# A change to a kernel

A Trainium2 kernel in Tile. Each change is traced through the code before it is run; then its result is given, and at the end why.

## The inputs

From the reference program:

~~~python
D_MODEL = 1024
BATCH = 1
SEQ = 512
DEPTH = 2
CHUNK = 64
N_MIXERS = 2
EPS = 1e-6
RET_HEADS = 4
RET_QK_DIM = D_MODEL // RET_HEADS
RET_V_DIM = 2 * D_MODEL // RET_HEADS
RET_QK_WIDTH = RET_HEADS * RET_QK_DIM
RET_WIDTH = RET_HEADS * RET_V_DIM
ROPE_BASE = 10000.0
ATT_HEADS = 16
ATT_HEAD_DIM = 2 * D_MODEL // ATT_HEADS
ATT_WIDTH = ATT_HEADS * ATT_HEAD_DIM
LEFT_CHUNKS = 8
BAND = (LEFT_CHUNKS + 1) * CHUNK
MAX_REL = 2 * CHUNK
N_RET_LAYERS = (DEPTH + 1) // 2
N_ATT_LAYERS = DEPTH // 2
kernel_name = "hybrid_retention_chunked_attention_adaln"
_drawn_inputs = setup_inputs
def setup_inputs(seed: int = 0) -> dict:
    key = jax.random.key(seed)
    ks = jax.random.split(key, 16)
    D = D_MODEL
    x = jax.random.normal(ks[0], (BATCH, SEQ, D), jnp.float32)
    c = jax.random.normal(ks[1], (BATCH, D), jnp.float32)
    offsets = jax.random.randint(ks[2], (BATCH, 1), 0, 4096, dtype=jnp.int32)
    positions = offsets + jnp.arange(SEQ, dtype=jnp.int32)[None, :]
    norm_g = 1.0 + 0.1 * jax.random.normal(ks[3], (DEPTH, D), jnp.float32)
    ada_w = jax.random.normal(ks[4], (DEPTH, D, 3 * D), jnp.float32) * D ** -0.5
    ada_b = 0.02 * jax.random.normal(ks[5], (DEPTH, 3 * D), jnp.float32)
    ret_w_in = jax.random.normal(ks[6], (N_RET_LAYERS, D, 2 * RET_QK_WIDTH + 2 * RET_WIDTH), jnp.float32) * D ** -0.5
    ret_gn_g = 1.0 + 0.1 * jax.random.normal(ks[7], (N_RET_LAYERS, RET_WIDTH), jnp.float32)
    ret_w_out = jax.random.normal(ks[8], (N_RET_LAYERS, RET_WIDTH, D), jnp.float32) * RET_WIDTH ** -0.5
    att_w_in = jax.random.normal(ks[9], (N_ATT_LAYERS, D, 4 * ATT_WIDTH), jnp.float32) * D ** -0.5
    att_q_g = 1.0 + 0.1 * jax.random.normal(ks[10], (N_ATT_LAYERS, ATT_HEAD_DIM), jnp.float32)
    att_k_g = 1.0 + 0.1 * jax.random.normal(ks[11], (N_ATT_LAYERS, ATT_HEAD_DIM), jnp.float32)
    att_rel_bias = 0.5 * jax.random.normal(ks[12], (N_ATT_LAYERS, ATT_HEADS, 2 * MAX_REL + 1), jnp.float32)
    att_w_out = jax.random.normal(ks[13], (N_ATT_LAYERS, ATT_WIDTH, D), jnp.float32) * ATT_WIDTH ** -0.5
    return {"x": x, "c": c, "positions": positions, "norm_g": norm_g, "ada_w": ada_w,
            "ada_b": ada_b, "ret_w_in": ret_w_in, "ret_gn_g": ret_gn_g, "ret_w_out": ret_w_out,
            "att_w_in": att_w_in, "att_q_g": att_q_g, "att_k_g": att_k_g,
            "att_rel_bias": att_rel_bias, "att_w_out": att_w_out}
def setup_inputs(seed=0):
    import zlib
    import numpy as np
    out = dict(_drawn_inputs(seed))
    spreads = {}
    factors = {'att_q_g': 8.0, 'att_k_g': 8.0}
    for name, (base, spread) in spreads.items():
        noise = np.random.default_rng([zlib.crc32(name.encode()), seed]).standard_normal(out[name].shape)
        drawn = base * np.exp(spread * noise) if base else spread * noise
        out[name] = __import__('jax').numpy.asarray(drawn.astype(out[name].dtype))
    for name, factor in factors.items():
        out[name] = (out[name] * factor).astype(out[name].dtype)
    return out
~~~

## The kernel

This version passes the check below.

~~~python
import math
from contextlib import ExitStack, contextmanager
import numpy as np
import concourse.bass as bass
import concourse.tile as tile
from concourse import mybir
from concourse.masks import make_identity
from concourse._compat import with_exitstack
F32 = mybir.dt.float32
F32R = mybir.dt.float32r
I32 = mybir.dt.int32
AF = mybir.ActivationFunctionType
ALU = mybir.AluOpType
P = 128
S = 512
D = 1024
NT = S // P
NK = D // P
W2 = 2 * D
RH = 4
AH = 16
EPS = 1e-6
NEG = -1e30
MAGIC = 12582912.0
def _two_pi_parts():
    c1 = math.floor(2 * math.pi * 2**9) / 2**9
    r = 2 * math.pi - c1
    c2 = math.floor(r * 2**21) / 2**21
    return c1, c2, r - c2
def f32(ap):
    return ap.bitcast(F32)
@with_exitstack
def hybrid_trunk_kernel(
    ctx: ExitStack,
    tc: tile.TileContext,
    x: bass.AP,
    c_row: bass.AP,
    positions: bass.AP,
    norm_t: bass.AP,
    ada_t: bass.AP,
    ada_bt: bass.AP,
    ret_w_in: bass.AP,
    ret_gn_t: bass.AP,
    ret_w_out: bass.AP,
    att_w_in: bass.AP,
    att_qg_t: bass.AP,
    att_kg_t: bass.AP,
    att_bias: bass.AP,
    att_w_out: bass.AP,
    inv_freq: bass.AP,
    decay: bass.AP,
    out: bass.AP,
):
    nc = tc.nc
    PS = bass.MemoryType.PSUM
    cp = ctx.enter_context(tc.tile_pool(name="cp", bufs=1))
    hp = ctx.enter_context(tc.tile_pool(name="hp", bufs=1))
    wp = ctx.enter_context(tc.tile_pool(name="wp", bufs=2))
    np_ = ctx.enter_context(tc.tile_pool(name="np", bufs=4))
    sp = ctx.enter_context(tc.tile_pool(name="sp", bufs=4))
    pm = ctx.enter_context(tc.tile_pool(name="pm", bufs=4, space=PS))
    pa = ctx.enter_context(tc.tile_pool(name="pa", bufs=4, space=PS))
    ident = cp.tile([P, P], F32, name="ident")
    make_identity(nc, ident)
    cond = cp.tile([P, D], F32, name="cond")
    nc.scalar.dma_start(cond[0:1, :], c_row)
    xs = [cp.tile([P, D], F32, name=f"x_{t}") for t in range(NT)]
    for t in range(NT):
        nc.sync.dma_start(xs[t], x[t * P : (t + 1) * P, :])
    ng = cp.tile([P, 2, NK], F32, name="ng")
    nc.scalar.dma_start(ng, norm_t)
    bt = cp.tile([P, 2, 24], F32, name="bt")
    nc.scalar.dma_start(bt, ada_bt)
    gn = cp.tile([P, 16], F32, name="gn")
    nc.gpsimd.dma_start(gn, ret_gn_t)
    qg = cp.tile([P, 1], F32, name="qg")
    nc.gpsimd.dma_start(qg, att_qg_t)
    kg = cp.tile([P, 1], F32, name="kg")
    kq = cp.tile([P, 1], F32, name="kq")
    nc.gpsimd.dma_start(kg, att_kg_t)
    ones = cp.tile([P, P], F32, name="ones")
    nc.vector.memset(ones, 1.0)
    ones_r = cp.tile([P, P], F32R, name="ones_r")
    nc.vector.tensor_copy(ones_r, ones)
    mhalf = cp.tile([P, 32], F32, name="mhalf")
    nc.gpsimd.memset(mhalf, -0.5)
    tick = cp.tile([P, 8], F32, name="tick")
    nc.vector.memset(tick, 0.0)
    with tc.high_priority():
        nc.scalar.activation(tick, tick, AF.Silu)
    nc.scalar.activation(cond[0:1, :], cond[0:1, :], AF.Silu)
    hT = {}
    def new_h(layer):
        hT["h"] = hp.tile([P, NK, S], F32R, tag="hTh", name=f"hTh_{layer}")
        hT["l"] = hp.tile([P, NK, S], F32R, tag="hTl", name=f"hTl_{layer}")
    gm = cp.tile([P, 2, NK], F32, name="gm")
    gs = cp.tile([P, 2, NK], F32, name="gs")
    sh = cp.tile([P, 2, NK], F32, name="sh")
    gates = [cp.tile([P, D], F32, name=f"gate_{i}") for i in range(2)]
    dp = ctx.enter_context(tc.tile_pool(name="dp", bufs=1, space=bass.MemoryType.DRAM))
    rows_of = [dp.tile([1, D], F32, name=f"gate_row_{i}") for i in range(2)]
    @contextmanager
    def in_order():
        code = nc.cur_bb.bb.instructions
        known, last = len(code), {}
        for i in code:
            last[i.engine] = i
        yield
        assert code is nc.cur_bb.bb.instructions
        for i in code[known:]:
            before = last.get(i.engine)
            if before is not None:
                tc.add_manual_dep(
                    i, before.name,
                    mybir.DependencyInfo(mybir.DependencyClass.NoSync, mybir.DependencyReason.DATA),
                    reason="in_order",
                )
            last[i.engine] = i
    def rstd_of(ss, n, w):
        ms = sp.tile([P, w], F32, tag="ms", name="ms")
        nc.gpsimd.tensor_scalar(ms, ss, 1.0 / n, EPS, ALU.mult, ALU.add)
        rs = sp.tile([P, w], F32, tag="rs", name="rs")
        nc.gpsimd.tensor_tensor(rs, ms, mhalf[:, :w], ALU.pow)
        return rs
    bg = cp.tile([P, 2, NK], F32, name="bg")
    def ada_bias(layer):
        nc.vector.scalar_tensor_tensor(
            bg[:, layer], bt[:, layer, NK : 2 * NK], 1.0, ng[:, layer], ALU.add, ALU.mult
        )
    def ada_dot(raw, layer, block):
        kind, k = divmod(block, NK)
        out = (sh, gs, gm)[kind][:, layer, k : k + 1]
        start = bg[:, layer, k : k + 1] if kind == 1 else bt[:, layer, block : block + 1]
        scale = ng[:, layer, k : k + 1] if kind == 1 else 1.0
        return nc.vector.tensor_tensor_reduce(raw, raw, cond, scale, start, ALU.mult, ALU.add, out)
    def gate_out(layer):
        nc.sync.dma_start(rows_of[layer].rearrange("a (b p) -> (a p) b", p=P), gm[:, layer])
    def gate_in(layer):
        nc.sync.dma_start(gates[layer], rows_of[layer].broadcast_to([P, D]))
    def column_sums(blocks, name):
        n = len(blocks)
        ps = pa.tile([P, n, P], F32, tag="pa", name=name)
        for j, a in enumerate(blocks):
            nc.tensor.transpose(ps[:, j, :], a, ident)
        sums = sp.tile([P, n], F32, tag=f"sums{n}", name=f"sums_{name}")
        nc.vector.tensor_reduce(sums, ps, mybir.AxisListType.X, ALU.add)
        return sums
    def norm_rows(t, tag):
        xn, ss = [], sp.tile([P, 2], F32, tag="ss", name=f"ss_{tag}_{t}")
        for half in range(2):
            xh = np_.tile([P, 512], F32, tag="p", name=f"xn_{tag}_{t}_{half}", bufs=6)
            src = xs[t][:, half * 512 : (half + 1) * 512]
            nc.scalar.activation(xh, src, AF.Square, accum_out=ss[:, half : half + 1])
            xn.append(xh)
        rs = rstd_of_halves(ss, tag, t)
        for half in range(2):
            src = xs[t][:, half * 512 : (half + 1) * 512]
            nc.vector.tensor_scalar(xn[half], src, rs, None, ALU.mult)
        return xn
    def rstd_of_halves(ss, tag, t):
        ms = sp.tile([P, 2], F32, tag="s1", name=f"s1_{tag}_{t}")
        nc.vector.tensor_scalar(ms[:, 0:1], ss[:, 0:1], 1.0 / D, EPS, ALU.mult, ALU.add)
        if ss.shape[1] == 2:
            nc.vector.scalar_tensor_tensor(
                ms[:, 1:2], ss[:, 1:2], 1.0 / D, ms[:, 0:1], ALU.mult, ALU.add
            )
        rs = sp.tile([P, 1], F32, tag="rs", name="rs")
        nc.gpsimd.tensor_tensor(rs, ms[:, ss.shape[1] - 1 : ss.shape[1]], mhalf[:, 0:1], ALU.pow)
        return rs
    def norm_tile(layer, t):
        xn = norm_rows(t, layer)
        tsl = slice(t * P, (t + 1) * P)
        for half in range(2):
            ps = pa.tile([P, 4, P], F32, tag="pa", name=f"hp_{layer}_{t}_{half}")
            for k in range(4):
                nc.tensor.transpose(ps[:, k, :], xn[half][:, k * P : (k + 1) * P], ident)
            h = np_.tile([P, 4, P], F32, tag="nat", name=f"h_{layer}_{t}_{half}")
            for k in range(4):
                kt = half * 4 + k
                g1, s1 = gs[:, layer, kt : kt + 1], sh[:, layer, kt : kt + 1]
                if half == 0:
                    nc.vector.tensor_scalar(h[:, k, :], ps[:, k, :], g1, s1, ALU.mult, ALU.add)
                else:
                    nc.scalar.activation(h[:, k, :], ps[:, k, :], AF.Identity, bias=s1, scale=g1)
            ksl = slice(half * 4, half * 4 + 4)
            nc.scalar.activation(hT["h"][:, ksl, tsl], h, AF.Copy)
            nc.vector.tensor_tensor(hT["l"][:, ksl, tsl], h, f32(hT["h"][:, ksl, tsl]), ALU.subtract)
    def load(parts, name, width=512, scale=None, w=None, k0=0, k1=4):
        if w is None:
            w = (
                wp.tile([P, 4, 512], F32, tag="raw", name=f"raw_{name}"),
                wp.tile([P, 4, 512], F32R, tag="whi", name=f"whi_{name}"),
                wp.tile([P, 4, 512], F32R, tag="wlo", name=f"wlo_{name}"),
            )
        raw, hi, lo = w
        for dst, src in parts:
            nc.sync.dma_start(
                raw[:, k0:k1, dst], src[k0 * P : k1 * P].rearrange("(k p) n -> p k n", p=P)
            )
        raw, hi, lo = (a[:, k0:k1, :width] for a in w)
        if scale is not None:
            for k in range(k1 - k0):
                nc.gpsimd.tensor_tensor(raw[:, k, :], raw[:, k, :], scale, ALU.mult)
        nc.scalar.activation(hi, raw, AF.Copy)
        nc.vector.tensor_tensor(lo, raw, f32(hi), ALU.subtract)
        return w
    def nat_mm(ps, ah, al, tsl, w, kt0, first, last, ks=range(4)):
        _, wh, wl = w
        for k in ks:
            a_h, a_l = ah(kt0 + k)[:, tsl], al(kt0 + k)[:, tsl]
            nc.tensor.matmul(ps, a_h, wh[:, k, :], start=first and k == 0, stop=False)
            nc.tensor.matmul(ps, a_h, wl[:, k, :], start=False, stop=False)
            nc.tensor.matmul(ps, a_l, wh[:, k, :], start=False, stop=last and k == 3)
    def tr_mm(ps, csl, w, kt0, first, last, ks=range(4)):
        _, wh, wl = w
        for k in ks:
            h, l = hT["h"][:, kt0 + k, :], hT["l"][:, kt0 + k, :]
            nc.tensor.matmul(ps, wh[:, k, csl], h, start=first and k == 0, stop=False)
            nc.tensor.matmul(ps, wh[:, k, csl], l, start=False, stop=False)
            nc.tensor.matmul(ps, wl[:, k, csl], h, start=False, stop=last and k == 3)
    hh = lambda kt: hT["h"][:, kt, :]
    hl = lambda kt: hT["l"][:, kt, :]
    class Chunk:
        def __init__(self, name, w_in, cols, transposed, evac, pool=pm, tag="pm"):
            self.name, self.w_in, self.cols, self.evac = name, w_in, cols, evac
            self.transposed, self.pool, self.tag = transposed, pool, tag
            self.width = sum(d.stop - d.start for d, _ in cols)
            self.n = self.width // P if transposed else 4
            self.ps, self.ready = [], {}
        def load(self, half, ks=range(4), parts=None):
            rows = slice(half * 512, (half + 1) * 512)
            self.w = load(
                [(d, self.w_in[rows, c0 : c0 + d.stop - d.start]) for d, c0 in self.cols],
                f"{self.name}_{half}", self.width, w=self.w if ks[0] else parts,
                k0=ks[0], k1=ks[-1] + 1,
            )
        def fetch(self, half):
            (_, c0), = self.cols
            raw, hi, lo = (
                wp.tile([P, 4, 512], F32R if a != "raw" else F32, tag=a, name=f"{a}_{self.name}_{half}")
                for a in ("raw", "whi", "wlo")
            )
            src = self.w_in[half * 512 : half * 512 + 512, c0 : c0 + 512]
            nc.sync.dma_start(raw, src.rearrange("(k p) n -> p k n", p=P))
            return raw, hi, lo
        def cut(self, w):
            raw, hi, lo = w
            nc.scalar.activation(hi, raw, AF.Copy)
            nc.vector.tensor_tensor(lo, raw, f32(hi), ALU.subtract)
        def unit(self, half, u, ks=range(4)):
            if half == 0 and ks[0] == 0:
                self.ps.append(
                    self.pool.tile([P, 512], F32, tag=self.tag, name=f"pm_{self.name}_{u}")
                )
            sl = slice(u * P, (u + 1) * P)
            if self.transposed:
                tr_mm(self.ps[u], sl, self.w, half * 4, half == 0, half == 1, ks)
            else:
                nat_mm(self.ps[u], hh, hl, sl, self.w, half * 4, half == 0, half == 1, ks)
            if half == 1 and ks[-1] == 3:
                self.evac(u, self.ps[u])
        def units(self, halves=(0, 1), loaded=False):
            for half in halves:
                for u in range(self.n):
                    def one(half=half, u=u):
                        if half in self.ready:
                            self.w = self.ready[half]
                        elif u == 0 and not loaded:
                            self.load(half)
                        self.unit(half, u)
                    yield one
    now = [0]
    later = {}
    def at(u, fn, *args):
        later.setdefault(max(u, now[0]), []).append((fn, args))
    def go(units):
        for one in units:
            one()
            now[0] += 1
            for u in sorted(later):
                if u <= now[0]:
                    for fn, args in later.pop(u):
                        fn(*args)
    ALLC = slice(0, 512)
    def split(hi, lo, src):
        part = nc.scalar.activation(hi, src, AF.Copy)
        nc.vector.tensor_tensor(lo, src, f32(hi), ALU.subtract)
        return part
    def out_proj(name, w_out, row0, ys, gate, part=3, store=None, t_outer=False, done=None, rstd=None):
        ws = [None, None]
        def unit(half, t):
            csl = slice(half * 512, (half + 1) * 512)
            if ws[half] is None:
                ws[half] = load(
                    [(ALLC, w_out[row0 : row0 + 512, csl])], f"{name}_{half}",
                    scale=gate[:, csl] if part > 1 else None,
                )
            yh, yl = ys()
            pool, tag = (pm, "pm") if store is None or t < 2 else (pa, "pa")
            ps = pool.tile([P, 512], F32, tag=tag, name=f"po_{name}_{half}_{t}")
            nat_mm(ps, lambda k: yh[k], lambda k: yl[k], slice(t * P, (t + 1) * P), ws[half], 0, True, True)
            rs = 1.0 if rstd is None else rstd()[:, t : t + 1]
            acc = xs[t][:, csl]
            if part == 0:
                nc.scalar.activation(acc, ps, AF.Copy, scale=rs)
            elif rstd is None:
                nc.vector.tensor_tensor(acc, ps, acc, ALU.add)
            else:
                nc.vector.scalar_tensor_tensor(acc, ps, rs, acc, ALU.mult, ALU.add)
            if half == 1 and done is not None:
                done(t)
            if store is not None:
                nc.scalar.dma_start(store[t * P : (t + 1) * P, csl], xs[t][:, csl])
        order = [(h, t) for t in range(NT) for h in range(2)]
        if not t_outer:
            order.sort()
        for h, t in order:
            yield lambda h=h, t=t: unit(h, t)
    new_h(0)
    l0 = ExitStack()
    tp = l0.enter_context(tc.tile_pool(name="tp", bufs=1))
    cos = tp.tile([P, S], F32, name="cos")
    sin = tp.tile([P, S], F32, name="sin")
    tiny = tp.tile([P, 64], F32, name="tiny")
    ifr, hpi = tiny[:, 0:1], tiny[:, 1:2]
    def rope_tables():
        V = nc.vector
        posi = np_.tile([P, S], I32, tag="nat", name="posi")
        posf = np_.tile([P, S], F32, tag="nat", name="posf")
        ang = np_.tile([P, S], F32, tag="nat", name="ang")
        n1 = np_.tile([P, S], F32, tag="nat", name="n1")
        n2 = posf
        nc.gpsimd.dma_start(posi, positions.broadcast_to([P, S]))
        nc.gpsimd.dma_start(ifr, inv_freq)
        nc.gpsimd.memset(hpi, math.pi / 2)
        c1, c2, c3 = _two_pi_parts()
        step = 2.0**11
        yield
        yield V.tensor_copy(posf, posi)
        yield V.tensor_scalar(ang, posf, ifr, None, ALU.mult)
        yield V.tensor_scalar(n1, ang, 1.0 / (2 * math.pi * step), MAGIC, ALU.mult, ALU.add)
        yield V.tensor_scalar(n1, n1, MAGIC, None, ALU.subtract)
        for c in (c1, c2):
            yield V.scalar_tensor_tensor(ang, n1, -c * step, ang, ALU.mult, ALU.add)
        yield V.tensor_scalar(n2, ang, 1.0 / (2 * math.pi), MAGIC, ALU.mult, ALU.add)
        yield V.tensor_scalar(n2, n2, MAGIC, None, ALU.subtract)
        for c in (c1, c2, c3):
            yield V.scalar_tensor_tensor(ang, n2, -c, ang, ALU.mult, ALU.add)
        yield V.scalar_tensor_tensor(ang, n1, -c3 * step, ang, ALU.mult, ALU.add)
        pi = float(np.nextafter(np.float32(math.pi), np.float32(0)))
        V.tensor_scalar(ang, ang, pi, -pi, ALU.min, ALU.max)
        nc.scalar.activation(sin, ang, AF.Sin)
        V.scalar_tensor_tensor(n1, ang, -1.0, ang, ALU.mult, ALU.max)
        yield nc.scalar.activation(cos, n1, AF.Sin, bias=hpi, scale=-1.0)
    with tc.tile_pool(name="st", bufs=1) as st, in_order():
        xT = st.tile([P, NK, S], F32, name="xT")
        wv = [[wp.tile([P, 4, 512], F32R, tag=a, name=f"{a}_rv0_{z}") for a in ("whi", "wlo")] for z in range(2)]
        wq = [[st.tile([P, 4, 512], F32R, name=f"{a}_rqk0_{z}") for a in ("whi", "wlo")] for z in range(2)]
        rows = ada_t[0, : 2 * D].rearrange("(g q p) k -> q p g k", g=2, q=NK)
        qk_in = ret_w_in[:, : 2 * D].rearrange("k (g c) -> k g c", g=2)
        raw, rw, hs, pair = {}, {}, {}, [None]
        def loads(k):
            raw[k] = st.tile([P, 2, D], F32, tag="ada", name=f"ada_0_{k}", bufs=3)
            nc.sync.dma_start(raw[k], rows[k])
            if k % 2 == 0:
                pair[0] = wp.tile([P, 4, 512], F32, tag="raw", name=f"raw_first_{k}")
            rw[k] = pair[0][:, k % 2 * 2 : k % 2 * 2 + 2, :]
            ksl = slice(k * P, (k + 1) * P)
            nc.sync.dma_start(rw[k][:, 0, :], ret_w_in[ksl, 2 * D : 2 * D + 512])
            nc.sync.dma_start(
                rw[k][:, 1, :].rearrange("p (g c) -> p g c", g=2), qk_in[ksl, :, 0:256]
            )
        ss, rs, xn, hps = {}, {}, {}, {}
        def square(t, i, n, engine):
            if i == 0:
                ss[t] = sp.tile([P, n], F32, tag="ss" if n == 2 else "ss1", name=f"ss_0_{t}")
            w = D // n
            term = xT[:, 4 + t % 2 * 2 : 6 + t % 2 * 2, :].rearrange("p a b -> p (a b)")[:, i * w : (i + 1) * w]
            src, acc = xs[t][:, i * w : (i + 1) * w], ss[t][:, i : i + 1]
            if engine is nc.scalar:
                nc.scalar.activation(term, src, AF.Square, accum_out=acc)
            else:
                nc.vector.tensor_tensor_reduce(term, src, src, 1.0, 0.0, ALU.mult, ALU.add, acc)
        def rstd_rows(t):
            rs[t] = rstd_of_halves(ss[t], 0, t)
        def norm(t, half, engine=nc.vector):
            xh = np_.tile([P, 512], F32, tag="p", name=f"xn_0_{t}_{half}", bufs=6)
            src = xs[t][:, half * 512 : (half + 1) * 512]
            if engine is nc.vector:
                nc.vector.tensor_scalar(xh, src, rs[t], None, ALU.mult)
            else:
                nc.scalar.activation(xh, src, AF.Copy, scale=rs[t])
            xn[t, half] = xh
        def turn(t, half):
            ps = pa.tile([P, 4, P], F32, tag="pa", name=f"hp_0_{t}_{half}")
            for k in range(4):
                nc.tensor.transpose(ps[:, k, :], xn[t, half][:, k * P : (k + 1) * P], ident)
            hps[t, half] = ps
        def keep(t, half):
            nc.scalar.activation(
                xT[:, half * 4 : half * 4 + 4, t * P : (t + 1) * P], hps[t, half], AF.Copy
            )
        def warm(n):
            for _ in range(n):
                nc.tensor.matmul(
                    idle, ones_r, ones_r.unsqueeze(1).broadcast_to([P, 4, P]), start=True, stop=True
                )
        def scale_sum(k):
            ada_dot(raw[k][:, 1, :], 0, NK + k)
        def shift_sum(k):
            ada_dot(raw[k][:, 0, :], 0, k)
        def w_hi(k, q):
            nc.scalar.activation((wv, wq)[q][k // 4][0][:, k % 4, :], rw[k][:, q, :], AF.Copy)
        def w_lo(k, q):
            hi, lo = (a[:, k % 4, :] for a in (wv, wq)[q][k // 4])
            nc.vector.tensor_tensor(lo, rw[k][:, q, :], f32(hi), ALU.subtract)
        def h_hi(k):
            hs[k] = np_.tile([P, S], F32, tag="p", name=f"h_0_{k}", bufs=6)
            nc.scalar.activation(
                hs[k], xT[:, k, :], AF.Identity, bias=sh[:, 0, k : k + 1], scale=gs[:, 0, k : k + 1]
            )
            nc.scalar.activation(hT["h"][:, k, :], hs[k], AF.Copy)
        def h_lo(k):
            nc.vector.tensor_tensor(hT["l"][:, k, :], hs[k], f32(hT["h"][:, k, :]), ALU.subtract)
        def products(k, q):
            wh, wl = (a[:, k % 4, :] for a in (wv, wq)[q][k // 4])
            ah, al = hT["h"][:, k, :], hT["l"][:, k, :]
            for z, (a, w) in enumerate(((ah, wh), (ah, wl), (al, wh))):
                for u in range(4):
                    if k == z == 0:
                        acc[q, u] = (pm, pa)[q].tile(
                            [P, 512], F32, tag=("pm", "pa")[q], name=f"pm_{('rv0', 'rqk0')[q]}_{u}"
                        )
                    usl = slice(u * P, (u + 1) * P)
                    l, r = (a[:, usl], w) if q == 0 else (w[:, usl], a)
                    nc.tensor.matmul(
                        acc[q, u], l, r, start=k == 0 and z == 0, stop=k == NK - 1 and z == 2
                    )
        A, V = nc.scalar, nc.vector
        acc = {}
        cps = [pm.tile([P, 512], F32, tag="pm", name=f"cp_{half}") for half in range(2)]
        idle = pm.tile([P, 4, P], F32, tag="pm", name="idle")
        for half in range(2):
            nc.tensor.matmul(
                cps[half], ones[0:1, :], cond[0:1, half * 512 : half * 512 + 512], start=True, stop=True
            )
        loads(0)
        loads(1)
        square(0, 0, 1, A)
        rstd_rows(0)
        square(1, 0, 1, V)
        rstd_rows(1)
        square(2, 0, 1, A)
        norm(0, 0)
        turn(0, 0)
        keep(0, 0)
        warm(2)
        norm(1, 0)
        turn(1, 0)
        rstd_rows(2)
        square(3, 0, 2, A)
        square(3, 1, 2, V)
        rstd_rows(3)
        ada_bias(0)
        warm(2)
        norm(2, 0)
        turn(2, 0)
        for half in range(2):
            A.activation(cond[:, half * 512 : half * 512 + 512], cps[half], AF.Copy)
        keep(1, 0)
        warm(2)
        norm(3, 0)
        turn(3, 0)
        scale_sum(0)
        keep(2, 0)
        w_hi(0, 0)
        keep(3, 0)
        warm(14)
        loads(2)
        rope = rope_tables()
        next(rope)
        shift_sum(0)
        h_hi(0)
        w_lo(0, 0)
        w_hi(1, 0)
        scale_sum(1)
        norm(0, 1, A)
        norm(1, 1, A)
        h_lo(0)
        products(0, 0)
        shift_sum(1)
        h_hi(1)
        norm(2, 1)
        norm(3, 1)
        w_lo(1, 0)
        h_lo(1)
        loads(3)
        for t in range(NT):
            turn(t, 1)
            keep(t, 1)
        products(1, 0)
        nc.vector.tensor_scalar(kq, qg, kg, float(P**-0.5), ALU.mult, ALU.mult)
        ada_bias(1)
        for k in range(2):
            w_hi(k, 1)
            w_lo(k, 1)
        products(0, 1)
        for k in range(2, NK):
            if k + 2 < NK:
                loads(k + 2)
            scale_sum(k)
            shift_sum(k)
            w_hi(k, 0)
            w_hi(k, 1)
            h_hi(k)
            w_lo(k, 0)
            w_lo(k, 1)
            for _ in range(2):
                next(rope, None)
            h_lo(k)
            products(k - 1, 1)
            products(k, 0)
            if k == NK - 1:
                first_v = []
                for u in range(4):
                    keep_v = np_.tile([P, 512], F32, tag="p", name=f"v_0_{u}", bufs=6)
                    first_v.append(keep_v)
            if k == 6:
                first_g = Chunk("rg0", ret_w_in, [(ALLC, 2 * D + W2)], True, None)
                first_g.ready = {0: first_g.fetch(0)}
        first_g.cut(first_g.ready[0])
        for u in range(4):
            nc.scalar.activation(first_v[u], acc[0, u], AF.Copy)
        products(NK - 1, 1)
    offs = (0, 512, 896, 1152)
    def probabilities(pool):
        pth, ptl = (pool.tile([P, 1280], F32R, name=a) for a in ("pth", "ptl"))
        return pth, ptl
    with l0:
        rp = l0.enter_context(tc.tile_pool(name="rp", bufs=1))
        pth, ptl = probabilities(rp)
        qk, vv, gg, pt, yy = {}, {}, {}, {}, {}
        def qk_evac(n, first=0):
            held = {}
            def evac(u, ps):
                u += first
                held[u] = ps
                if u % 2 == 0:
                    return
                which = "q" if u == 1 else "k"
                t1, t2 = held[u - 1], held[u]
                prod = []
                for a, b in ((t1, cos), (t2, sin), (t1, sin), (t2, cos)):
                    m = np_.tile([P, S], F32, tag="nat", name=f"rt_{n}_{u}_{len(prod)}")
                    nc.vector.tensor_tensor(m, a, b, ALU.mult)
                    prod.append(m)
                for d, (m0, m1, op) in enumerate(
                    ((prod[0], prod[1], ALU.subtract), (prod[2], prod[3], ALU.add))
                ):
                    nc.vector.tensor_tensor(m0, m0, m1, op)
                    hi = rp.tile([P, S], F32R, tag=f"{which}h", name=f"{which}h_{n}_{d}", bufs=2)
                    lo = rp.tile([P, S], F32R, tag=f"{which}l", name=f"{which}l_{n}_{d}", bufs=2)
                    split(hi, lo, m0)
                    qk[n, which, d] = (hi, lo)
            return evac
        def do_qk(n):
            cols = [(slice(0, 256), n * 256), (slice(256, 512), D + n * 256)]
            return Chunk(f"rqk{n}", ret_w_in, cols, True, qk_evac(n)).units()
        def v_evac(n):
            def evac(t, ps):
                if t == 0:
                    vv[n] = [rp.tile([P, NT, 512], F32R, tag=a, name=f"{a}_{n}") for a in ("vh", "vl")]
                hi, lo = (a[:, t, :] for a in vv[n])
                split(hi, lo, ps)
                vv[n, t] = (hi, lo)
            return evac
        def do_v(n):
            return Chunk(f"rv{n}", ret_w_in, [(ALLC, 2 * D + n * 512)], False, v_evac(n)).units()
        def do_g(n):
            def evac(t, ps):
                g = rp.tile([P, 512], F32, tag="g", name=f"g_{n}_{t}", bufs=4)
                nc.scalar.activation(g, ps, AF.Silu)
                gg[n, t] = g
            if n == 0:
                first_g.evac = evac
                return first_g.units()
            return Chunk(f"rg{n}", ret_w_in, [(ALLC, 2 * D + W2 + n * 512)], True, evac).units()
        def decays(n):
            dec = rp.tile([P, S], F32, tag="dec", name=f"dec_{n}")
            nc.gpsimd.memset(dec[64:128, 0:64], 0.0)
            for a in range(2):
                nc.gpsimd.dma_start(
                    dec[64 * a : 64 * a + 64, 64 * a :],
                    bass.AP(decay.tensor, n * 2560 + 127 + 1280 * a, [[608, 2], [-1, 32], [1, S - 64 * a]]),
                )
            pt[n] = dec
        def scores(n, j):
            dec = pt[n]
            w = S - j * P
            w0 = w
            ps = pa.tile([P, 512], F32, tag="pa", name=f"st_{n}_{j}")
            i = 0
            for d in range(2):
                (qh, ql), (kh, kl) = qk[n, "q", d], qk[n, "k", d]
                ksl = slice(j * P, (j + 1) * P)
                for a, b in ((kh, qh), (kh, ql), (kl, qh)):
                    nc.tensor.matmul(
                        ps[:, :w0], a[:, ksl], b[:, S - w0 :], start=i == 0, stop=i == 5
                    )
                    i += 1
            pf = np_.tile([P, 512], F32, tag="nat", name=f"pf_{n}_{j}")
            nc.vector.tensor_tensor(pf[:, :w], ps[:, w0 - w : w0], dec[:, :w], ALU.mult)
            d0 = offs[j]
            split(pth[:, d0 : d0 + w], ptl[:, d0 : d0 + w], pf[:, :w])
        rstd = {}
        def mix(n, f):
            ps = pa.tile([P, 512], F32, tag="pa", name=f"ro_{n}_{f}")
            fsl = slice(f * P, (f + 1) * P)
            for j in range(NT):
                w = S - j * P
                vh, vl = vv[n, j]
                psl = slice(offs[j], offs[j] + w)
                for z, (a, b) in enumerate(((vh, pth), (vh, ptl), (vl, pth))):
                    nc.tensor.matmul(
                        ps[:, S - w :], a[:, fsl], b[:, psl],
                        start=j == 0 and z == 0, stop=j == 3 and z == 2,
                    )
            if f == 0:
                rstd[n] = rp.tile([P, S], F32, tag="sq", name=f"sq_{n}")
                nc.scalar.activation(rstd[n], ps, AF.Square)
            else:
                sq = np_.tile([P, S], F32, tag="p", name=f"sq_{n}_{f}", bufs=6)
                nc.scalar.activation(sq, ps, AF.Square)
                nc.gpsimd.tensor_tensor(rstd[n], rstd[n], sq, ALU.add)
            y = np_.tile([P, S], F32, tag="p", name=f"y_{n}_{f}", bufs=6)
            nc.vector.tensor_tensor(y, ps, gg[n, f], ALU.mult)
            a, b = ("yh", "yl") if n < 3 else (("qh", "ql"), ("kh", "kl"))[f % 2]
            hi = rp.tile([P, S], F32R, tag=a, name=f"yh_{n}_{f}", bufs=4 if n < 3 else 2)
            lo = rp.tile([P, S], F32R, tag=b, name=f"yl_{n}_{f}", bufs=4 if n < 3 else 2)
            g1 = gn[:, n * 4 + f : n * 4 + f + 1]
            nc.scalar.activation(hi, y, AF.Copy, scale=g1)
            nc.vector.scalar_tensor_tensor(lo, y, g1, f32(hi), ALU.mult, ALU.subtract)
            yy.setdefault(n, ([], []))
            yy[n][0].append(hi)
            yy[n][1].append(lo)
        def norm_y(n):
            ps = column_sums([rstd[n][:, t * P : (t + 1) * P] for t in range(NT)], f"ss_{n}")
            ms = sp.tile([P, NT], F32, tag="ms4", name=f"ms_{n}")
            nc.vector.tensor_scalar(ms, ps, 1.0 / 512, EPS, ALU.mult, ALU.add)
            rs = rp.tile([P, NT], F32, tag="rs", name=f"rs_{n}", bufs=4)
            nc.gpsimd.tensor_tensor(rs, ms, mhalf[:, :NT], ALU.pow)
            rstd[n] = rs
        def hang_scores(n, u):
            at(u - 2, decays, n)
            for j in range(NT):
                at(u + j, scores, n, j)
        def hang_mix(n, u):
            for t in range(NT):
                at(u + t, mix, n, t)
            at(u + 4, norm_y, n)
        def outp(n, **kw):
            return out_proj(f"r{n}", ret_w_out, n * 512, lambda: yy[n], gates[0], n, rstd=lambda: rstd[n], **kw)
        def side_load(layer, block):
            raw = np_.tile([P, D], F32, tag="ada", name=f"ada_{layer}_{block}", bufs=2)
            src = x if layer is None else ada_t[layer]
            tc.keep_in_program_order(nc.sync.dma_start(raw, src[block * P : (block + 1) * P, :]))
            held[layer, block] = raw
        def side_sum(layer, block):
            raw = held.pop((layer, block))
            if layer is None:
                tc.keep_in_program_order(
                    nc.vector.tensor_tensor(xs[block], xs[block], gates[0], ALU.mult)
                )
                tc.keep_in_program_order(nc.vector.tensor_tensor(xs[block], xs[block], raw, ALU.add))
                return
            tc.keep_in_program_order(ada_dot(raw, layer, block))
            if block == 23:
                at(now[0] + 2, gate_out, layer)
                at(now[0] + 4, gate_in, layer)
        held = {}
        blocks = [(0, 16 + b) for b in range(8)]
        blocks += [(1, b) for b in (*range(8, 16), *range(8), *range(16, 24))]
        for t in range(NT):
            blocks.insert(23 + 2 * t, (None, t))
        for z, (layer, block) in enumerate(blocks):
            u = 4 + z * 11 // 4
            at(max(u - 4, 0), side_load, layer, block)
            at(u, side_sum, layer, block)
        with in_order():
            ev = v_evac(0)
            for u in range(4):
                ev(u, first_v[u])
            first_g.ready[1] = first_g.fetch(1)
            first_g.cut(first_g.ready[1])
            for _ in rope:
                pass
        ev = qk_evac(0)
        for u in range(4):
            ev(u, acc[1, u])
        hang_scores(0, now[0] + 4)
        for n in range(RH):
            if n:
                go(do_qk(n))
                hang_scores(n, now[0] + 3)
                if n < 3:
                    go(outp(n - 1))
                go(do_v(n))
            u = now[0]
            hang_mix(n, u + 6 if n else u + 8)
            go(do_g(n))
        go(outp(2))
        def qk_cols(b):
            return [(slice(0, 256), b * 256), (slice(256, 512), W2 + b * 256)]
        def done(t):
            at(now[0] + 1, norm_tile, 1, t)
        new_h(1)
        early = Chunk("aqk0", att_w_in, qk_cols(0), False, None)
        early.load(0, parts=(
            wp.tile([P, 4, 512], F32, tag="raw", name="raw_aqk0_0"),
            rp.tile([P, 4, 512], F32R, tag="vh", name="whi_aqk0_0"),
            rp.tile([P, 4, 512], F32R, tag="vl", name="wlo_aqk0_0"),
        ))
        go(outp(3, t_outer=True, done=done))
        go(early.units((0,), True))
    with ExitStack() as l1:
        ap = l1.enter_context(tc.tile_pool(name="ap", bufs=1))
        pth, ptl = probabilities(ap)
        QB = 2
        qT, kT, vv, gg, yy = {}, {}, {}, {}, {}
        def do_qk(b, begun=None):
            nat = []
            def evac(t, ps):
                ss = sp.tile([P, 4], F32, tag="ss4", name=f"qss_{b}_{t}")
                qn = np_.tile([P, 4, P], F32, tag="p", name=f"qn_{b}_{t}", bufs=6)
                ps4 = ps.rearrange("p (a d) -> p a d", d=P)
                for a in range(4):
                    nc.scalar.activation(
                        qn[:, a, :], ps4[:, a, :], AF.Square, accum_out=ss[:, a : a + 1]
                    )
                rs = rstd_of(ss, P, 4)
                nc.vector.tensor_tensor(
                    qn, ps4, rs.unsqueeze(2).broadcast_to([P, 4, P]), ALU.mult
                )
                nat.append(qn)
            def turn(a):
                ps = pa.tile([P, 512], F32, tag="pa", name=f"qt_{b}_{a}")
                for t in range(NT):
                    nc.tensor.transpose(ps[:, t * P : (t + 1) * P], nat[t][:, a, :], ident)
                w = "q" if a < 2 else "k"
                hi = ap.tile([P, S], F32R, tag=f"{w}h", name=f"{w}h_{b}_{a}", bufs=QB)
                lo = ap.tile([P, S], F32R, tag=f"{w}l", name=f"{w}l_{b}_{a}", bufs=QB)
                if a < 2:
                    split(hi, lo, ps)
                    qT[2 * b + a] = (hi, lo)
                else:
                    nc.scalar.activation(hi, ps, AF.Copy, scale=kq)
                    nc.vector.scalar_tensor_tensor(lo, ps, kq, f32(hi), ALU.mult, ALU.subtract)
                    kT[2 * b + a - 2] = (hi, lo)
            for i, a in enumerate((0, 2, 1, 3)):
                at(now[0] + (8 if begun else 10) + i // 2, turn, a)
            if begun:
                begun.evac = evac
                return begun.units((1,))
            return Chunk(f"aqk{b}", att_w_in, qk_cols(b), False, evac).units()
        def do_v(g):
            def evac(t, ps):
                hi = ap.tile([P, 512], F32R, tag="vh", name=f"vh_{g}_{t}", bufs=4)
                lo = ap.tile([P, 512], F32R, tag="vl", name=f"vl_{g}_{t}", bufs=4)
                split(hi, lo, ps)
                vv[g, t] = (hi, lo)
            return Chunk(f"av{g}", att_w_in, [(ALLC, 2 * W2 + g * 512)], False, evac).units()
        def do_g(g):
            def evac(u, ps):
                th = np_.tile([P, S], F32, tag="nat", name=f"th_{g}_{u}")
                nc.scalar.activation(th, ps, AF.Tanh, scale=0.5)
                sg = ap.tile([P, S], F32, tag="g", name=f"sg_{g}_{u}", bufs=4)
                nc.vector.scalar_tensor_tensor(sg, th, 1.0, ps, ALU.add, ALU.mult)
                gg[4 * g + u] = sg
            return Chunk(f"ag{g}", att_w_in, [(ALLC, 3 * W2 + g * 512)], True, evac).units()
        brs, pns, ay = {}, {}, {}
        def bias(h):
            br = ap.tile([P, S], F32, tag="br", name=f"br_{h}", bufs=2)
            nc.gpsimd.memset(br[0:64, 448:512], NEG)
            for a, w in ((0, 448), (1, 512)):
                nc.gpsimd.dma_start(
                    br[64 * a : 64 * a + 64, :w],
                    bass.AP(att_bias.tensor, h * 2560 + 127 + 1216 * a, [[608, 2], [-1, 32], [1, w]]),
                )
            brs[h] = br
        def softmax(h, i):
            br = brs[h]
            (qh, ql), (kh, kl) = qT[h], kT[h]
            w = (i + 1) * P
            w0 = w
            qsl = slice(i * P, (i + 1) * P)
            ps = pa.tile([P, 512], F32, tag="pa", name=f"as_{h}_{i}")
            for z, (a, b) in enumerate(((qh, kh), (qh, kl), (ql, kh))):
                nc.tensor.matmul(ps[:, :w0], a[:, qsl], b[:, :w0], start=z == 0, stop=z == 2)
            p = np_.tile([P, S], F32, tag="p", name=f"p_{h}_{i}", bufs=6)
            mx = sp.tile([P, 1], F32, tag="mx", name=f"mx_{h}_{i}")
            nc.vector.tensor_tensor_reduce(
                p[:, :w], ps[:, :w], br[:, S - w :], 1.0, -3.0e38, ALU.add, ALU.max, mx
            )
            nm = sp.tile([P, 1], F32, tag="nm", name=f"nm_{h}_{i}")
            nc.vector.tensor_scalar(nm, mx, -1.0, None, ALU.mult)
            sm = sp.tile([P, 1], F32, tag="sm", name=f"sm_{h}_{i}")
            nc.scalar.activation(p[:, :w], p[:, :w], AF.Exp, bias=nm, accum_out=sm)
            ri = sp.tile([P, 1], F32, tag="ri", name=f"ri_{h}_{i}")
            nc.vector.reciprocal(ri, sm)
            nc.vector.tensor_scalar(p[:, :w], p[:, :w], ri, None, ALU.mult)
            pns[h, i] = p
        def turn(h, js):
            ps = pa.tile([P, 512], F32, tag="pa", name=f"pt_{h}_{js[0]}")
            o = 0
            for j in js:
                for i in range(j, NT):
                    nc.tensor.transpose(
                        ps[:, o : o + P], pns[h, i][:, j * P : (j + 1) * P], ident
                    )
                    o += P
            o = 0
            for j in js:
                w = S - j * P
                d0 = offs[j]
                split(pth[:, d0 : d0 + w], ptl[:, d0 : d0 + w], ps[:, o : o + w])
                o += w
        def mix(h):
            g, u = divmod(h, 4)
            ps = pa.tile([P, 512], F32, tag="pa", name=f"ao_{h}")
            dsl = slice(u * P, (u + 1) * P)
            for j in range(NT):
                w = S - j * P
                vh, vl = vv[g, j]
                psl = slice(offs[j], offs[j] + w)
                for z, (a, b) in enumerate(((vh, pth), (vh, ptl), (vl, pth))):
                    nc.tensor.matmul(
                        ps[:, S - w :], a[:, dsl], b[:, psl],
                        start=j == 0 and z == 0, stop=j == 3 and z == 2,
                    )
            y = np_.tile([P, S], F32, tag="nat", name=f"ay_{h}")
            nc.vector.scalar_tensor_tensor(y, ps, 0.5, gg[h], ALU.mult, ALU.mult)
            ay[h] = y
        def finish(h):
            g, u = divmod(h, 4)
            if g < 3:
                hi = ap.tile([P, S], F32R, tag="yh", name=f"yh_{h}", bufs=4)
                lo = ap.tile([P, S], F32R, tag="yl", name=f"yl_{h}", bufs=4)
            else:
                if not last_y:
                    last_y["h"] = hp.tile([P, NK, S], F32R, tag="hTh", name="yh_last")
                    last_y["l"] = hp.tile([P, NK, S], F32R, tag="hTl", name="yl_last")
                hi, lo = last_y["h"][:, u, :], last_y["l"][:, u, :]
            split(hi, lo, ay[h])
            yy[h] = (hi, lo)
        def hang(h, a, b, c, d=0):
            at(a - 3, bias, h)
            for i in range(NT):
                at(a + i // 2, softmax, h, i)
            for i, js in enumerate(((0,), (1,), (2, 3))):
                at(b + (i + 1) // 2, turn, h, js)
            at(c, mix, h)
            at(max(c, d), finish, h)
        def outp(g):
            hs = range(4 * g, 4 * g + 4)
            return out_proj(
                f"a{g}", att_w_out, g * 512, lambda: ([yy[h][0] for h in hs], [yy[h][1] for h in hs]),
                gates[1], 3, out if g == 3 else None, g == 3,
            )
        last_y = {}
        go(do_qk(0, early))
        go(do_g(0))
        for n in range(4):
            u = now[0] + 8
            d = u + 8 if n == 3 else 0
            hang(4 * n, u - 5, u - 1, u + 2, d)
            hang(4 * n + 1, u + 2, u + 5, u + 8, d)
            if n < 3:
                hang(4 * n + 2, u + 11, u + 14, u + 17)
                hang(4 * n + 3, u + 16, u + 18, u + 23)
            else:
                hang(4 * n + 2, u + 11, u + 12, u + 14)
                hang(4 * n + 3, u + 12, u + 14, u + 16)
            go(do_v(n))
            go(do_qk(2 * n + 1))
            if n < 3:
                go(do_qk(2 * n + 2))
                go(do_g(n + 1))
                if n < 2:
                    go(outp(n))
            else:
                go(outp(2))
                go(outp(3))
_INS = [
    "x", "c_row", "positions", "norm_t", "ada_t", "ada_bt", "ret_w_in", "ret_gn_t", "ret_w_out",
    "att_w_in", "att_qg_t", "att_kg_t", "att_bias", "att_w_out", "inv_freq", "decay",
]
def _constants():
    inv = np.array([int(v, 16) for v in _INV_FREQ_HEX.split()], dtype=np.uint32).view(np.float32)
    dist = np.abs(np.arange(640) - 127).astype(np.float64)
    rows = []
    for h in range(RH):
        lg = np.log(np.float32(1.0 - 2.0 ** (-5.0 - h)))
        rows.append(np.exp(np.float64(lg) * dist) * 256.0**-0.5)
    return inv.reshape(P, 1), np.tile(np.stack(rows).astype(np.float32), (1, 4))
_INV_FREQ_HEX = """
3f800000 3f6e39f8 3f5dafd7 3f4e4bad 3f3ff911 3f32a506 3f263de0 3f1ab32b 3f0ff59a 3f05f6ef 3ef953cf 3ee8045f
3ed7e89b 3ec8eb24 3ebaf81b 3eadfcff 3ea1e89b 3e96aaea 3e8c3504 3e827909 3e72d423 3e61f835 3e5247ed 3e43ae7c
3e361887 3e297409 3e1db040 3e12bd91 3e088d77 3dfe24e0 3dec7fd6 3ddc1466 3dcccccd 3dbe94c6 3db15978 3da50956
3d99940d 3d8eea6b 3d84fe4d 3d778513 3d6655c2 3d5657e4 3d47763f 3d399d19 3d2cba15 3d20bc1d 3d159348 3d0b30cc
3d0186e3 3cf11177 3ce054d2 3cd0c1a8 3cc2434f 3cb4c691 3ca8398b 3c9c8b97 3c91ad39 3c879008 3c7c4d33 3c6ac8e7
3c5a7bf2 3c4b50b3 3c3d3311 3c301052 3c23d70a 3c187705 3c0de12d 3c040779 3bf5b9b0 3be4aa46 3bd4ca15 3bc6040f
3bb8449c 3bab7983 3b9f91cc 3b947dae 3b8a2e77 3b80967d 3b6f520e 3b5eb47a 3b4f3e38 3b40dac5 3b33770f 3b270153
3b1b690d 3b109edb 3b06946f 3afa78f0 3ae91528 3ad8e673 3ac9d75c 3abbd3ed 3aaec98e 3aa2a6f7 3a975c0e 3a8cd9db
3a83126f 3a73f1a3 3a6301e2 3a533f28 3a44948c 3a36ee9e 3a2a3b44 3a1e69a5 3a136a16 3a092e02 39ff4fac 39ed95e2
39dd1725 39cdbd96 39bf74d7 39b229fa 39a5cb60 399a489e 398f9272 39859aa9 3978a815 39676492 395753e4 394860c1
393a7753 392d8529 39217916 39164324 390bd472 39021f2b 38f22ce2 38e15c91
"""
def kernel(x, c, positions, norm_g, ada_w, ada_b, ret_w_in, ret_gn_g, ret_w_out,
           att_w_in, att_q_g, att_k_g, att_rel_bias, att_w_out):
    import concourse.bacc as _bacc
    from concourse.bass_utils import run_bass_kernel_spmd as _run
    inv, decay = _constants()
    rel = np.asarray(att_rel_bias)[0]
    bias = np.concatenate(
        [np.broadcast_to(rel[:, 256:], (AH, 383)), rel[:, 256:0:-1], rel[:, 0:1]] * 4, axis=1
    )
    ab = np.asarray(ada_b)
    given = {
        "x": np.asarray(x)[0],
        "c_row": np.asarray(c).reshape(1, D),
        "positions": np.asarray(positions),
        "norm_t": np.asarray(norm_g).reshape(2, NK, P).transpose(2, 0, 1),
        "ada_t": np.asarray(ada_w).transpose(0, 2, 1),
        "ada_bt": ab.reshape(2, 24, P).transpose(2, 0, 1),
        "ret_w_in": np.asarray(ret_w_in)[0],
        "ret_gn_t": np.asarray(ret_gn_g).reshape(16, P).T,
        "ret_w_out": np.asarray(ret_w_out)[0],
        "att_w_in": np.asarray(att_w_in)[0],
        "att_qg_t": np.asarray(att_q_g).reshape(P, 1),
        "att_kg_t": np.asarray(att_k_g).reshape(P, 1),
        "att_bias": bias,
        "att_w_out": np.asarray(att_w_out)[0],
        "inv_freq": inv,
        "decay": decay,
    }
    nc = _bacc.Bacc(
        "TRN2", target_bir_lowering=False, num_devices=1, dynamic_dma_scratch_size=4096
    )
    arrays, args = {}, []
    for name in _INS:
        a = np.ascontiguousarray(given[name])
        arrays[f"in_{name}_dram"] = a
        args.append(
            nc.dram_tensor(f"in_{name}_dram", a.shape, mybir.dt.from_np(a.dtype), kind="ExternalInput").ap()
        )
    args.append(nc.dram_tensor("out_0_dram", (S, D), F32, kind="ExternalOutput").ap())
    with tile.TileContext(nc, schedule_with_timeline_sim=True) as tc:
        hybrid_trunk_kernel(tc, *args)
    r = _run(nc, [arrays], core_ids=[0])
    return r.results[0]["out_0_dram"].reshape(1, S, D)
~~~

## The check

Each version is built for the chip and then run in the instruction-level simulator with its race detector on. The run must end, and the outputs must be finite and agree with the reference within bounds. A version can fail by a data race, a semaphore race, a deadlock, NaN or inf, wrong values, a read of memory that it has not written, or a refusal by the build. The simulator fills memory that was never written with NaN and refuses most reads of bytes that still belong to an earlier tile. Tile gives a tile its slot at its first write; tiles of one tag take their slots in the order in which the code first writes them, while other ready work may be reordered; a deadlock over slots is found when the kernel is built.

## Change 1, to the kernel above

~~~diff
--- before.py
+++ after.py
@@ -855,7 +855,7 @@
         def hang(h, a, b, c, d=0):
             at(a - 3, bias, h)
             for i in range(NT):
-                at(a + i // 2, softmax, h, i)
+                at(a + i // 2, softmax, h, NT - 1 - i)
             for i, js in enumerate(((0,), (1,), (2, 3))):
                 at(b + (i + 1) // 2, turn, h, js)
             at(c, mix, h)
~~~

### Trace

1. The diff has one hunk, in `hang`. `at(a + i // 2, softmax, h, i)` becomes `at(a + i // 2, softmax, h, NT - 1 - i)`. Row tiles 3 and 2 are now issued at `a`, and 1 and 0 at `a+1`. It touches the order of tiles in `np_` tag "p" (6 slots), PSUM tag "pa" (4 slots) and `sp` tags "mx", "nm", "sm", "ri". Shapes and indices stay.

2. Are values affected? For i=3, `w=512` and the bias slice is `br[:, 0:]`; for i=0, `w=128` and the slice is `br[:, 384:]`. Each row tile depends only on its own i, and `pns[h, i] = p` is keyed by i. No arithmetic changes.

3. Is every `pns` entry present when `turn` is called? The tightest case is n=3, `hang(4*n+2, u+11, u+12, u+14)`: the last two softmaxes and the first turn share u+12. The softmaxes are appended first, so no key is missing.

4. The small tags: `mx`, `nm`, `sm` and `ri` live inside one softmax call, with 4 slots each. Reversal permutes them and keeps nothing longer.

5. Tag "p" in an ordinary iteration (n=0). `u = now+8`; after `do_v`, now=u; after `do_qk(1)`, now=u+8. `do_qk(2)` runs units u+8 to u+15, and its evacs in the last four write qn0..qn3. Its turns are set at `now+10`: a=0 and 2 at u+18, a=1 and 3 at u+19. Every qn tile is read by all four, so none is free before the turn for a=3.

6. Head C (4n+2) has turns at u+14 and u+15, so its p tiles can drain. Head D is `hang(4*n+3, u+16, u+18, u+23)`: softmaxes at u+16 and u+17. Four qn tiles plus the first two p tiles fill all 6 slots. The last two p tiles need a release.

7. Where does that release come from in the old order? p0 and p1 own slots. At u+18 the list holds D's `turn (0,)` first, because `hang` registered it before `do_qk` was called. Its first transpose reads `pns[h, 0]`. Column block j is read only from rows `for i in range(j, NT)`, so p0 is read by that single transpose and is then free; p2 takes its slot. Then qt_0 and qt_2 pass, and `turn (1,)` starts with p1. With both readers of p1 done, p3 takes that slot. The old order makes progress despite eight tiles wanting six slots.

8. The new order: p3 and p2 own the slots; p1 and p0 wait. p3 is read by `turn (0,)`, `(1,)` and `(2, 3)`; p2 likewise by all three. Can either be freed early? Both need `turn (2, 3)`, so neither is freed at u+18.

9. Can the qn tiles be freed instead? Order of first writes in "pa" is as_3, as_2, as_1, as_0, pt_0, qt_0, qt_2, pt_1, pt_2, qt_1, qt_3. The first write of pt_0 is the transpose of `pns[h, 0]`, which needs p0. p0 needs a slot; the qn slots need qt_1 and qt_3, both behind pt_0 in the tag. The cycle closes: p0, qn release, qt_3, pt_0, p0.

10. Does it open if ready transposes of p2 or p3 could claim pt_0 first? as_1 and as_0 keep two "pa" slots, since the VectorE reduce that reads each must write a p tile without a slot. pt_0 keeps a third, lacking p0 and p1. qt_0 and qt_2 may pass through the fourth, but pt_1 then takes it and cannot finish without p1. All four are held, and pt_2, qt_1 and qt_3 never start. The cycle remains.

11. Other heads: for head C, qn2 of the following projection could take p0's slot after `turn (0,)`; that still holds. Head B drains before the seventh tile is required. These do not undo step 9.

12. Ranking: no race or wrong value was found. The slot cycle for head 4n+3 with n=0 depends on slot counts and tag order, not timing, so the forecast is that the build finds a deadlock.

Verdict before the run: it deadlocks (chance of passing: 8 in 100).

### Result

The version deadlocked.

~~~text
DeadlockException: Deadlock detected!
Tile br_5_4999 (needed by I-5000, InstMemset from kernel.py::783) is waiting for a slot of tag 'br' of pool 'ap' (bufs=2); all of that tag's slots are held by br_3_4315, br_4_4839.
Tile p_3_1_4479 (needed by I-4481, InstCustomDveAnt from kernel.py::801) is waiting for a slot of tag 'p' of pool 'np' (bufs=6); all of that tag's slots are held by p_3_2_4427, p_3_3_4413, qn_2_0_4305, qn_2_1_4332, qn_2_2_4362, qn_2_3_4399.
Tile whi_av1_0_4821 (needed by I-4824, InstActivation from kernel.py::204) is waiting for a slot of tag 'whi' of pool 'wp' (bufs=2); all of that tag's slots are held by whi_a0_0_4689, whi_a0_1_4755.
Tile raw_aqk3_0_5033 (needed by I-5036, InstDMACopy from kernel.py::197) is waiting for a slot of tag 'raw' of pool 'wp' (bufs=2); all of that tag's slots are held by raw_av1_0_4820, raw_av1_1_4938.
Tile po_a0_0_3_4740 (needed by I-4741, InstMatmult from kernel.py::211) is waiting for a slot of tag 'pm' of pool 'pm' (bufs=4); all of that tag's slots are held by pm_ag1_3_4586, po_a0_0_0_4698, po_a0_0_1_4712, po_a0_0_2_4726.
If the tiles on a line above must be live at the same time, raise bufs= for their tag or give some of them another tag.
  line 957, in kernel: with tile.TileContext(nc, schedule_with_timeline_sim=True) as tc:
~~~

## Trying a fix

Step 9 found this cycle: `p_3_1` waits on tag "p", whose 6 slots are held by `p_3_2`, `p_3_3` and `qn_2_0` to `qn_2_3`. The repair must place all four projection turns, ending at `u + 19`, before the first `turn` of head `4 * n + 3`.

~~~diff
--- before.py
+++ after.py
@@ -877,5 +877,5 @@
             if n < 3:
                 hang(4 * n + 2, u + 11, u + 14, u + 17)
-                hang(4 * n + 3, u + 16, u + 18, u + 23)
+                hang(4 * n + 3, u + 16, u + 20, u + 23)
             else:
                 hang(4 * n + 2, u + 11, u + 12, u + 14)
~~~

The "pa" order becomes the four `as` tiles, `qt` 0, 2, 1, 3, then `pt`. With two `as` tiles held, two slots still let every `qt` pass, freeing four `qn` tiles for the last two p tiles. Head turns land at `u + 20` and `u + 21`, before `mix` at `u + 23` and the next softmax at `u + 27` or later. The risk is a hidden second slot cycle; the printed counts show none. Chance of passing: 88 in 100.

The patched version passed the check.

The run confirms that the reversed order builds and agrees with the reference once head `4 * n + 3` turns after the projection; it was not run on a chip. The patch cures the fault and gives up two units of room between those turns and `mix`. "The repair must place" is too strong: going back to the ascending row order also serves. The forecast's "pa" order omits `ao` of head `4 * n + 2`, which `mix` at `u + 17` writes between two `as` tiles.

## Why change 1 failed

The deciding rule is in the check's text: tiles of one tag are first written in code order, so a tile whose first write cannot run yet also holds back the later tiles of its tag, even while a slot is free. Before the change the ascending row order, together with the loop `for i in range(j, NT)`, kept the slots moving. Row 0 is read only by `turn (0,)` and row 1 by the first two turns, so they hand their slots to rows 2 and 3.

On a chip. The build stops while the instructions are being ordered, so no program exists and nothing reaches a chip.

The trace in hindsight. Steps 5 to 9 decided it. The message names the same six holders of tag "p" as steps 6 and 8; it does not print the order in "pa", which follows from the code.

Step 9 is false in "as_3, as_2, as_1, as_0, pt_0": `at(c, mix, h)` with c = u+17 for head 2 puts `ao_2` between as_2 and as_1. It is able to run and leave, so the cycle stands.

Step 10's "All four are held" is a guess about PSUM: the message names no waiter of tag 'pa', and its TensorE line is `po_a0_0_3`. The result settles the doubt in step 10 that some other order might escape, but not by which route. The patched version passes with the rows still reversed, so with these slot counts the reversal alone does not deadlock; it did so together with the turns of head `4 * n + 3` placed ahead of the projection's.

To carry over. When a change reorders writers of a shared slot tag, list the last reader of each tile and check that enough of the tiles holding the tag's slots can be released before the remaining ones are written. Here a triangular reader loop made row 0 short-lived and row 3 long-lived.
